# A change to a kernel

A Trainium2 kernel in Tile. Each change is traced through the code before it is run; then its result is given, and at the end why.

## The inputs

From the reference program:

~~~python
D_MODEL = 1024
BATCH = 1
SEQ = 1024
DEPTH = 1
DEC_BATCH = 8
DEC_SEQ = 8
PAST_LEN = 8192
PAGE_SIZE = 128
SGU_WIDTH = D_MODEL
SGU_GROUPS = 4
SGU_CHUNK = 128
MLSTM_WIDTH = D_MODEL
MLSTM_HEADS = 4
MLSTM_DK = MLSTM_WIDTH // MLSTM_HEADS
MLSTM_DV = MLSTM_WIDTH // MLSTM_HEADS
MLSTM_CHUNK = 128
POOL_WIDTH = D_MODEL
POOL_WINDOWS = (2, 4, 8, 16)
POOL_GROUPS = 4
POOL_BUF = 15
N_BRANCH = 3
EPS = 1e-6
IN_SIZES = (N_BRANCH * D_MODEL, SGU_WIDTH, SGU_WIDTH, SGU_WIDTH,
            MLSTM_WIDTH, MLSTM_WIDTH, MLSTM_WIDTH, MLSTM_WIDTH, MLSTM_WIDTH,
            MLSTM_HEADS, MLSTM_HEADS, POOL_WIDTH, POOL_WIDTH)
N_IN = sum(IN_SIZES)
kernel_name = "gated_sgu_mlstm_pool_decoder_step"
_first_inputs = setup_inputs
_narrow_inputs = setup_inputs
~~~

The reference program's inputs, by name, type and shape:

~~~text
x_prompt: float32 [1, 1024, 1024]
x_sample: float32 [8, 8, 1024]
c_prompt: float32 [1, 1024]
c_sample: float32 [8, 1024]
state_mlstm_C: float32 [1, 8, 4, 256, 256]
state_mlstm_n: float32 [1, 8, 4, 256]
state_mlstm_m: float32 [1, 8, 4]
state_pool: float32 [1, 8, 15, 1024]
w_mod: float32 [1, 1024, 3072]
b_mod: float32 [1, 3072]
norm_g: float32 [1, 1024]
w_in: float32 [1, 1024, 13320]
b_if: float32 [1, 8]
sgu_ln_g: float32 [1, 1024]
sgu_ln_b: float32 [1, 1024]
w_sgu: float32 [1, 4, 128, 128]
b_sgu: float32 [1, 4, 128]
mlstm_norm_g: float32 [1, 1024]
w_pool: float32 [1, 4, 256, 256]
pool_scale: float32 [1, 1024]
w_br_a: float32 [1, 1024, 1024]
w_br_b: float32 [1, 1024, 1024]
w_br_c: float32 [1, 1024, 1024]
w_out: float32 [1, 1024, 1024]
final_norm_g: float32 [1024]
~~~

## The kernel

This version passes the check below. Parts that the changes do not touch are left out, as marked.

~~~python
import numpy as np
import concourse.bacc as bacc
import concourse.bass as bass
import concourse.tile as tile
from concourse import mybir
from concourse.bass_utils import run_bass_kernel_spmd
F32 = mybir.dt.float32
F32R = mybir.dt.float32r
AF = mybir.ActivationFunctionType
ALU = mybir.AluOpType
PSUM = bass.MemoryType.PSUM
DRAM = bass.MemoryType.DRAM
D = 1024
TP = 1024
NB = 8
TS = 64
T = TP + TS
NH = 4
KT = 8
EPS = 1e-6
NEG = -1e30
GROUPS = ((0, 364), (364, 362), (726, 362))
# ... lines 23 to 25 left out
QK = 2
NQ = KT // QK
PW = 264
class Stream:
# ... lines 30 to 36 left out
    def add(self, src, cols=256):
# ... lines 38 to 42 left out
    def load(self):
        if self.nload >= len(self.loads):
            return
        ent = self.loads[self.nload]
        p, q, _ = ent
        t = self.kb.wraw.tile([128, QK, PW], F32, tag="raw", name=f"raw{self.nload}")
        self.kb.nc.sync.dma_start(t[:, :, : p["cols"]], p["src"][:, q * QK : (q + 1) * QK, :])
        ent[2] = t
        self.nload += 1
    def step(self):
        if self.nprep >= len(self.loads):
            return
        while self.nload < min(self.nprep + self.ahead, len(self.loads)):
            self.load()
        p, q, t = self.loads[self.nprep]
        kb = self.kb
        n = p["cols"]
        if p["hi"] is None:
            p["hi"] = kb.wsp.tile([128, KT, PW], F32R, tag="whi", name=f"whi{self.nprep}")
            p["lo"] = kb.wsp.tile([128, KT, PW], F32R, tag="wlo", name=f"wlo{self.nprep}")
        sl = slice(q * QK, (q + 1) * QK)
        hi = p["hi"][:, sl, :n]
        kb.A.copy(hi, t[:, :, :n])
        kb.V.tensor_tensor(out=p["lo"][:, sl, :n], in0=t[:, :, :n], in1=hi.bitcast(F32), op=ALU.subtract)
        p["done"] += 1
        self.loads[self.nprep][2] = None
        self.nprep += 1
        while self.nload < min(self.nprep + self.ahead, len(self.loads)):
            self.load()
    def need(self, p):
        while p["done"] < NQ:
            self.step()
# ... lines 75 to 77 left out
class Builder:
    def __init__(self, tc, ins, outs):
# ... lines 80 to 83 left out
        self.V = tc.nc.vector
        self.A = tc.nc.scalar
        self.G = tc.nc.gpsimd
        self.PE = tc.nc.tensor
# ... lines 88 to 90 left out
    def nm(self, s):
        self.uid += 1
        return f"{s}_{self.uid}"
    def slot(self, shape, dt=F32, name="s"):
        n = int(np.prod(shape[1:]))
        assert n <= SW, shape
        t = self.slots.tile([128, SW], dt, tag="s", name=self.nm(name))
        v = t[: shape[0], :n]
        if len(shape) == 3:
            v = v.rearrange("p (a b) -> p a b", b=shape[2])
        elif len(shape) == 4:
            v = v.rearrange("p (a b c) -> p a b c", b=shape[2], c=shape[3])
        return v
    def ps(self):
        return self.psum.tile([128, 512], F32, tag="ps", name=self.nm("ps"))
    def const(self, shape, name, dt=F32):
        return self.consts.tile(shape, dt, name=name)
    def cload(self, key, shape=None, src=None):
        src = self.i[key] if src is None else src
        t = self.const(list(shape or src.shape), "c_" + key)
        self.S.dma_start(t, src)
        return t
    def split(self, src, hi, lo):
        self.A.copy(hi, src)
        self.V.tensor_tensor(out=lo, in0=src, in1=hi.bitcast(F32), op=ALU.subtract)
# ... lines 116 to 120 left out
        self.G.tensor_tensor(out=y, in0=x, in1=self.mhalf[:p, :n], op=ALU.pow)
    def rsqrt_end(self, y, x, t):
        self.V.scalar_tensor_tensor(out=t, in0=y, scalar=-0.5, in1=x, op0=ALU.mult, op1=ALU.mult)
        self.V.tensor_tensor(out=t, in0=t, in1=y, op=ALU.mult)
        self.V.scalar_tensor_tensor(out=y, in0=t, scalar=1.5, in1=y, op0=ALU.add, op1=ALU.mult)
    def tick(self, n=1):
        for _ in range(n):
            while self.side:
# ... lines 129 to 131 left out
                except StopIteration:
                    self.side.pop(0)
            else:
                return
    def drain(self):
        while self.side:
            self.tick()
    def prep_some(self, panel, u, total):
        want = -(-NQ * (u + 2) // max(1, total - 1))
        nxt = self.st.queue.index(panel) + 1
        if nxt < len(self.st.queue):
            p = self.st.queue[nxt]
            while p["done"] < min(NQ, want):
                self.st.step()
    def b_panel(self, panel, acts, evac, nk=KT, kouter=False, hook=None):
        self.st.need(panel)
        hi, lo = panel["hi"], panel["lo"]
        units = [(f, g) for f in range(2) for g in range(3)]
        def mms(ps, f, g, k):
            g0, n = GROUPS[g]
            ah, al = acts[k]
            fs = slice(f * 128, f * 128 + 128)
            trip = ((hi, ah), (hi, al), (lo, ah))
            for j, (w, a) in enumerate(trip):
                self.PE.matmul(ps[:, :n], w[:, k, fs], a[:, g0 : g0 + n],
                               start=(k == 0 and j == 0), stop=(k == nk - 1 and j == 2))
        if kouter:
            pss = [self.ps() for _ in units]
            for k in range(nk):
                if hook is not None:
                    hook(k)
                for (f, g), p in zip(units, pss):
                    mms(p, f, g, k)
                self.prep_some(panel, k, nk)
            for (f, g), p in zip(units, pss):
                evac(f, g, p[:, : GROUPS[g][1]])
            return
        for u, (f, g) in enumerate(units):
            p = self.ps()
            for k in range(nk):
                mms(p, f, g, k)
            evac(f, g, p[:, : GROUPS[g][1]])
            self.prep_some(panel, u, len(units))
            self.tick()
    def a_panel(self, panel, acts, stack, evac, cols=256):
        self.st.need(panel)
        hi, lo = panel["hi"], panel["lo"]
        for t in range(9):
            p = self.ps()
            if t < 8:
                ts = slice(t * 128, t * 128 + 128)
                for k in range(KT):
                    ah, al = acts[k]
                    for j, (a, w) in enumerate(((ah, hi), (ah, lo), (al, hi))):
                        self.PE.matmul(p[:, :cols], a[:, ts], w[:, k, :cols],
                                       start=(k == 0 and j == 0), stop=(k == KT - 1 and j == 2))
                evac(t, p[:, :cols])
            else:
                for k in range(KT):
                    for j, w in enumerate((hi, lo)):
                        self.PE.matmul(p[:, :cols], stack[:, k, :], w[:, k, :cols],
                                       start=(k == 0 and j == 0), stop=(k == KT - 1 and j == 1))
                r = self.tmp.tile([64, PW], F32, tag="smp", name=self.nm("smp"), bufs=2)
                self.A.copy(r[:, :cols], p[64:128, :cols])
                self.V.tensor_tensor(out=r[:, :cols], in0=r[:, :cols], in1=p[0:64, :cols], op=ALU.add)
                evac(t, r[:, :cols])
            self.prep_some(panel, t, 9)
            self.tick()
    def build(self):
        tc = self.tc
        with (
            tc.tile_pool(name="consts", bufs=1) as self.consts,
            tc.tile_pool(name="wraw", bufs=5) as self.wraw,
            tc.tile_pool(name="wsp", bufs=2) as self.wsp,
            tc.tile_pool(name="tmp", bufs=3) as self.tmp,
            tc.tile_pool(name="slots", bufs=33) as self.slots,
            tc.tile_pool(name="psum", bufs=8, space=PSUM) as self.psum,
            tc.tile_pool(name="dram", bufs=1, space=DRAM) as self.dram,
# ... lines 210 to 214 left out
    def body(self):
        i = self.i
        self.st = st = Stream(self)
        pan = {}
        order = (["q"], ["va"], ["k"], ["v"], ["zb"], ["ob"])
        for (nm_,) in order:
            for n in range(4):
                g = nm_ == "zb" and n == 0
                src = i["w_zb0"] if g else i["w_in"][self.PANEL[nm_] + n]
                pan[nm_, n] = st.add(src, 264 if g else 256)
        for n in range(4):
            for nm_ in ("p", "zc"):
                pan[nm_, n] = st.add(i["w_in"][self.PANEL[nm_] + n])
        for n in range(4):
            for nm_ in ("u", "za"):
                pan[nm_, n] = st.add(i["w_in"][self.PANEL[nm_] + n])
        for n in range(12):
            pan["mg", n] = st.add(i["w_in"][self.PANEL["mg"] + n])
        for x in (2, 0, 1):
            for n in range(4):
                pan["br", x, n] = st.add(i["w_br"][x * 4 + n])
        for n in range(4):
            pan["out", n] = st.add(i["w_out"][n])
        self.pan = pan
        self.qd = self.dtile([8, 128, T], "qd")
# ... lines 240 to 244 left out
        self.yd = {x: [self.dtile([128, T], f"yd{x}_{f}") for f in range(8)] for x in (0, 2)}
# ... lines 246 to 253 left out
        self.merge_gates()
        self.finish()
    def start(self):
        i, V, A, G, PE, S = self.i, self.V, self.A, self.G, self.PE, self.S
        cT = self.cload("cT")
        raws, xs = {}, []
        def ssload(k):
            if k < KT:
                raws[k] = [self.slot([128, 4, 256], name="ss") for _ in range(2)]
                for j in range(2):
                    S.dma_start(raws[k][j], i["w_ms"][k, j])
        def xload():
            k = len(xs)
            x = self.slot([128, T], name="x")
# ... lines 268 to 291 stand in the diff
        self.mhalf = self.const([128, 16], "mhalf")
        G.memset(self.mhalf, -0.5)
        ones = self.const([128, 1], "ones")
        G.memset(ones, 1.0)
        self.scs = self.slot([128, KT, 64], F32R, name="scs")
        V.tensor_copy(self.scs, zero.unsqueeze(1).to_broadcast([128, KT, 64]))
        sc = self.const([128, KT, 9], "sc")
        A.activation(sc, cT, AF.Tanh, scale=0.5)
        V.scalar_tensor_tensor(out=sc, in0=sc, scalar=1.0, in1=cT, op0=ALU.add, op1=ALU.mult)
# ... lines 301 to 329 stand in the diff
                for j in range(2):
# ... lines 331 to 372 stand in the diff
            V.tensor_scalar(ms[:, :8], p[:, :8], 1.0 / D, EPS, ALU.mult, ALU.add)
            V.tensor_scalar(ms[:64, 8:9], p[:64, 8:9], 1.0 / D, EPS, ALU.mult, ALU.add)
            self.rsqrt(rs, ms, rt)
        def rms_rows():
            for b in range(3):
                p = self.ps()
                n = 0
                for t in range(4 * b, min(9, 4 * b + 4)):
                    m = 128 if t < 8 else 64
                    PE.matmul(p[:, n : n + m], rs[:m, t : t + 1].to_broadcast([m, 128]), self.ident[:m, :m],
# ... lines 383 to 477 stand in the diff
        def evac(f, g, ps):
            g0, w = GROUPS[g]
            if g == 0:
                st[f] = self.slot([128, T], name="row")
            if scale is None:
                self.A.copy(st[f][:, g0 : g0 + w], ps)
            else:
                self.A.mul(st[f][:, g0 : g0 + w], ps, scale)
            if g == 2:
                self.G.dma_start(dst[2 * n + f], st.pop(f))
        return evac
    def gen_gate(self):
        i, V, S, PE = self.i, self.V, self.S, self.PE
        row = self.slot([9, D], name="gate")
        bm = self.slot([9, D], name="bgate")
        S.dma_start(bm, i["bmodg"].partition_broadcast(9))
        yield
        for n in range(4):
            w = []
            for j in range(2):
                raw = self.slot([128, 4, 256], name="wg")
                S.dma_start(raw, i["w_mg"][n][:, j * 4 : j * 4 + 4, :])
                w.append([raw, self.slot([128, 4, 256], F32R, name="wgh"), self.slot([128, 4, 256], F32R, name="wgl")])
            yield
            for j in range(2):
                self.split(*w[j])
                yield
            p = self.ps()
            for k in range(KT):
                for j in (1, 2):
                    PE.matmul(p[:64, :256], self.scs[:, k, :], w[k // 4][j][:, k % 4, :],
                              start=(k == 0 and j == 1), stop=(k == KT - 1 and j == 2))
            r = row[:, n * 256 : n * 256 + 256]
            self.A.copy(r, p[32:41, :256])
            V.tensor_tensor(out=r, in0=r, in1=p[0:9, :256], op=ALU.add)
            V.tensor_tensor(out=r, in0=r, in1=bm[:, n * 256 : n * 256 + 256], op=ALU.add)
            yield
        V.tensor_scalar(row, row, 0.5, None, ALU.mult)
        self.G.dma_start(self.gated, row)
        yield
    def inputs_of_mixers(self):
        i, V, A, G, S = self.i, self.V, self.A, self.G, self.S
        sg = self.slot([128, 2, NH, 128], name="sgc")
        self.w_sguT, self.bsgu = sg[:, 0], sg[:, 1]
        S.dma_start(self.w_sguT, i["w_sguT"])
        self.w_sguS = self.cload("w_sguS")
        cm = self.slot([128, 128], name="keep")
        S.dma_start(cm, i["keep"])
        cms = self.slot([64, 64], name="keepS")
        S.dma_start(cms, i["keepS"])
        S.dma_start(self.bsgu, i["b_sgu"].partition_broadcast(128))
        self.maskp = self.cload("maskp")
        self.masks = self.cload("masks")
        self.bmask = self.cload("bmask")
        self.bif = self.cload("b_ifT")
        self.sm0 = self.cload("state_mT")
        self.n0 = self.cload("state_nT")
        self.ngc = self.cload("mnorm_gT")
# ... lines 536 to 542 stand in the diff
            V.tensor_tensor(out=self.w_sguS[:, g, :], in0=self.w_sguS[:, g, :], in1=cms, op=ALU.mult)
        V.tensor_scalar(self.bsgu, self.bsgu, 0.5, None, ALU.mult)
        V.tensor_scalar(self.ngc, self.ngc, 0.5, None, ALU.mult)
        V.tensor_scalar(self.psc, self.psc, 0.5, None, ALU.mult)
        self.va = [self.slot([128, D], name="va") for _ in range(9)]
        for n in range(4):
            def evac(t, src, n=n):
                m = src.shape[0]
                A.activation(self.va[t][:m, n * 256 : n * 256 + 256], src, AF.Gelu_apprx_tanh)
            self.a_panel(self.pan["va", n], self.h, self.hs, evac)
        self.drain()
        self.side = [self.gen_ln(), self.gen_sgu()]
        for n in range(4):
            self.b_panel(self.pan["k", n], self.h, self.evac_rows(n, self.kd, 0.0625))
        for n in range(4):
            self.a_panel(self.pan["v", n], self.h, self.hs, self.evac_tok(n, self.vd, "copy"))
        self.drain()
        self.gsb = self.const([128, 9, 8], "gsb")
        for n in range(4):
            if n == 1:
                self.side = [self.gen_gates()]
            self.a_panel(self.pan["zb", n], self.h, self.hs, self.evac_tok(n, self.zd, "silu"),
                         cols=264 if n == 0 else 256)
        for n in range(4):
            self.a_panel(self.pan["ob", n], self.h, self.hs, self.evac_tok(n, self.od, "tanh"))
        self.drain()
    def evac_tok(self, n, dst, kind):
        V, A = self.V, self.A
        st = {}
        def evac(t, src):
            m = src.shape[0]
            if t % 4 == 0:
                st[0] = self.slot([128, 4, 256], name="tok")
            out = st[0][:m, t % 4, :]
            v = src[:, :256]
            if kind == "copy":
                if m == 64:
                    V.tensor_copy(out, v)
                else:
                    A.copy(out, v)
            elif kind == "tanh":
                A.activation(out, v, AF.Tanh, scale=0.5)
            else:
                th = self.tmp.tile([128, 364], F32, tag="tt", name=self.nm("th"), bufs=4)
                A.activation(th[:m, :256], v, AF.Tanh, scale=0.5)
                V.scalar_tensor_tensor(out=out, in0=th[:m, :256], scalar=1.0, in1=v, op0=ALU.add, op1=ALU.mult)
                if src.shape[1] > 256:
                    A.copy(self.gsb[:m, t, :], src[:, 256:264])
            cs = slice(n * 256, n * 256 + 256)
            if t == 8:
                self.G.dma_start(dst[TP:T, cs], out)
            elif t % 4 == 3:
                r0 = (t - 3) * 128
                self.G.dma_start(dst[r0 : r0 + 512, cs].rearrange("(c p) f -> p c f", p=128), st[0])
        return evac
    def gen_ln(self):
        i, V, G, S = self.i, self.V, self.G, self.S
# ... lines 600 to 603 left out
        mv = self.const([128, 9, 2], "ln_mv")
        var = self.const([128, 9], "ln_var")
        rs = self.const([128, 9], "ln_rs")
        rt = self.const([128, 9], "ln_rt")
        V.memset(mv, 1.0)
        for t in range(9):
            m = 128 if t < 8 else 64
            b6 = self.tmp.tile([128, 2, 6], F32, tag="b6", name=self.nm("b6"))
# ... lines 612 to 618 left out
        for t in range(9):
            m = 128 if t < 8 else 64
            a = self.va[t][:m]
            V.tensor_scalar(a, a, mv[:m, t, 0:1], rs[:m, t : t + 1], ALU.subtract, ALU.mult)
# ... lines 623 to 627 left out
    def gen_sgu(self):
        V, G, PE = self.V, self.G, self.PE
        for f in range(8):
            g = f // 2
            fs = slice(f * 128, f * 128 + 128)
            s = self.slot([128, T], name="s")
            for b in range(3):
                p = self.ps()
                if b < 2:
                    for j in range(4):
                        PE.matmul(p[:, j * 128 : j * 128 + 128], self.va[b * 4 + j][:, fs], self.w_sguT[:, g, :],
                                  start=True, stop=True)
                    V.scalar_tensor_tensor(
                        out=s[:, b * 512 : b * 512 + 512].rearrange("p (c t) -> p c t", t=128),
                        in0=p.rearrange("p (c t) -> p c t", t=128), scalar=0.5,
                        in1=self.bsgu[:, g, :].unsqueeze(1).to_broadcast([128, 4, 128]), op0=ALU.mult, op1=ALU.add)
                else:
                    PE.matmul(p[:, :64], self.va[8][:64, fs], self.w_sguS[:, g, :], start=True, stop=True)
                    V.scalar_tensor_tensor(
                        out=s[:, TP:T].rearrange("p (c t) -> p c t", t=8),
                        in0=p[:, :64].rearrange("p (c t) -> p c t", t=8), scalar=0.5,
                        in1=self.bsgu[:, g, 0:8].unsqueeze(1).to_broadcast([128, 8, 8]), op0=ALU.mult, op1=ALU.add)
# ... lines 650 to 652 left out
    def gen_gates(self):
        i, V, A, G, PE, S = self.i, self.V, self.A, self.G, self.PE, self.S
        row = lambda nm_: self.slot([NH, T], name=nm_)
        kp, ng = row("kp"), row("ngr")
        S.dma_start(kp, i["rst"])
        S.dma_start(ng, i["rstneg"])
        ir, fr = row("ir"), row("fr")
        for which, dst in ((0, ir), (1, fr)):
            for b in range(3):
                p = self.ps()
                n = 0
                for t in range(b * 4, min(9, b * 4 + 4)):
                    m = 128 if t < 8 else 64
                    PE.transpose(p[:NH, n : n + m], self.gsb[:m, t, which * 4 : which * 4 + 4], self.ident[:m, :m])
# ... lines 667 to 669 left out
        ab = row("ab")
        V.scalar_tensor_tensor(out=ab, in0=fr, scalar=-1.0, in1=fr, op0=ALU.mult, op1=ALU.max)
        A.activation(ab, ab, AF.Exp, scale=-1.0)
        yield
        A.activation(ab, ab, AF.Ln, bias=1.0)
        V.scalar_tensor_tensor(out=fr, in0=fr, scalar=0.0, in1=ab, op0=ALU.min, op1=ALU.subtract)
# ... lines 676 to 679 left out
        V.tensor_tensor(out=ir, in0=ir, in1=b, op=ALU.subtract)
# ... lines 681 to 684 left out
        mc = self.const([NH, 17], "mc")
        mo = self.const([NH, 8], "mo")
        me = self.const([NH, 16], "me")
        dec = self.const([NH, 16], "dec")
        mns = self.const([NH, 8], "mns")
        V.memset(mc, 0.0)
        V.tensor_tensor_scan(mo, cm[:, 127:TP:128], b[:, 127:TP:128], 0.0, ALU.max, ALU.add)
# ... lines 692 to 695 left out
        parts = ((0, 8, 128, 0), (TP, 8, 8, 8))
# ... lines 697 to 699 left out
        def col(r, p):
            o, c, l, j = p
            return r[:, j : j + c].unsqueeze(2).to_broadcast([NH, c, l])
# ... lines 703 to 706 left out
        V.tensor_copy(me[:, 0:8], m[:, 127:TP:128])
        V.tensor_copy(me[:, 8:16], m[:, TP + 7 : T : 8])
        V.tensor_tensor(out=dec, in0=mc[:, :16], in1=me, op=ALU.subtract)
        A.activation(dec, dec, AF.Exp)
        G.dma_start(self.decd, dec)
        V.tensor_tensor(out=mns, in0=me[:, 8:16], in1=b[:, TP + 7 : T : 8], op=ALU.add)
# ... lines 713 to 715 left out
        for p in parts:
            V.tensor_tensor(out=view(wi, p), in0=col(mc, p), in1=view(m, p), op=ALU.subtract)
# ... lines 718 to 720 left out
        V.tensor_tensor(out=b, in0=b, in1=m, op=ALU.add)
        A.activation(b, b, AF.Exp, scale=-1.0)
# ... lines 723 to 729 left out
        for p in parts:
            V.tensor_tensor(out=view(we, p), in0=view(ir, p), in1=col(me, p), op=ALU.subtract)
        A.activation(we, we, AF.Exp)
        yield
        self.cols = self.const([128, 3, 9, NH], "cols")
        pc = self.ps()
        for q, r in enumerate((ir, b, we)):
# ... lines 737 to 742 left out
        pv = pc[:, :108].rearrange("p (q t h) -> p q t h", t=9, h=NH)
# ... lines 744 to 749 left out
    def pool_branch(self):
        i, V, A, G, S = self.i, self.V, self.A, self.G, self.S
        npp = self.const([128, 8, PB], "npp")
        nps = self.slot([128, 8, 8, PB], name="nps")
        for g in range(4):
# ... lines 755 to 760 left out
            def evac_p(f, gr, ps, g=g, pbs=pbs, pss=pss):
                g0, n = GROUPS[gr]
# ... lines 763 to 775 left out
            def gen_pool(g=g, w=w, pbs=pbs, pss=pss, gates=gates, wsl=wsl):
                pooled = {}
                for f in range(2):
                    pb, sb = pbs[f], pss[f]
                    cur, cs = pb, sb
                    bufs = [self.slot([128, 16 + TP], name="pa") for _ in range(2 if w > 2 else 1)]
# ... lines 782 to 805 left out
                    hi = self.slot([128, T], F32R, name="phi")
                    lo = self.slot([128, T], F32R, name="plo")
# ... lines 808 to 810 left out
                for f in range(2):
                    for gr in range(3):
                        g0, n = GROUPS[gr]
                        p = self.ps()
                        fs = slice(f * 128, f * 128 + 128)
                        for k in range(2):
                            ah, al = pooled[k]
# ... lines 818 to 830 left out
            def evac_z(f, gr, ps, g=g, gates=gates):
                g0, n = GROUPS[gr]
# ... lines 833 to 838 left out
    def merge_gates(self):
        V, A, G, S = self.V, self.A, self.G, self.S
        self.side += [self.gen_prompt(), self.gen_sample()]
        for n in range(4):
# ... lines 843 to 845 left out
            def evac_u(f, g, ps):
                g0, w = GROUPS[g]
# ... lines 848 to 851 left out
            def evac_za(f, g, ps, n=n):
                g0, w = GROUPS[g]
# ... lines 854 to 863 left out
        for n in range(12):
            st = {}
            def evac(f, g, ps, n=n):
                g0, w = GROUPS[g]
# ... lines 868 to 881 left out
        for _ in range(3):
            self.prep_tile(x)
    def prep_tile(self, x):
# ... lines 885 to 887 left out
        raw = self.slot([128, T], name="yraw")
        self.S.dma_start(raw, self.ybd[k] if x == 1 else self.yd[x][k])
        hi = self.slot([128, T], F32R, name="yhi")
        lo = self.slot([128, T], F32R, name="ylo")
        self.split(raw, hi, lo)
        self.acts[x].append((hi, lo))
    def free_and_prep(self, cur, x):
        def hook(k):
            if k > 1:
                self.prep_tile(x)
        return hook
    def lstm_tail(self, c, m, t1, st6, den, zb):
        V, G = self.V, self.G
        sm = self.tmp.tile([128, 8, NH], F32, tag="lsm", name=self.nm("lsm"), bufs=2)
# ... lines 902 to 905 left out
        V.tensor_tensor(out=r, in0=den[:m], in1=self.cols[:m, 1, c, :], op=ALU.max)
        V.reciprocal(r, r)
        V.tensor_tensor(out=v, in0=r, in1=r, op=ALU.mult)
        V.tensor_tensor(out=v, in0=v, in1=mv[:m, :, 1], op=ALU.mult)
        V.tensor_scalar(v, v, EPS, None, ALU.add)
        self.rsqrt(rs, v, rt)
        V.tensor_tensor(out=rs, in0=rs, in1=r, op=ALU.mult)
# ... lines 913 to 915 left out
        V.tensor_tensor(out=t1[:m], in0=t1[:m], in1=zb[:m], op=ALU.mult)
        yield
    def lstm_out(self, m, t1, t0):
        V, G, PE = self.V, self.G, self.PE
        tf = t1.rearrange("p h e -> p (h e)")
        yb = self.slot([128, 8, 128], name="yb")
        for j in range(2):
            p = self.ps()
            pv = p.rearrange("p (f t) -> p f t", t=128)
# ... lines 925 to 930 left out
    def weights_rows(self, c, m, t0, mask):
        rb = self.slot([128, 2, NH, m], name="rb")
# ... lines 933 to 935 left out
    def gen_prompt(self):
        V, A, G, PE, S = self.V, self.A, self.G, self.PE, self.S
# ... lines 938 to 953 left out
        nxt = loads(0)
        yield
        for c in range(8):
            q, k, rb = nxt
# ... lines 958 to 983 left out
            if c < 7:
                nxt = loads(c + 1)
# ... lines 986 to 1027 left out
    def gen_sample(self):
        i, V, A, G, PE, S = self.i, self.V, self.A, self.G, self.PE, self.S
# ... lines 1030 to 1033 left out
        rb = self.weights_rows(c, m, t0, self.masks)
# ... lines 1035 to 1039 left out
        V.tensor_tensor(out=rb[:m, 0], in0=rb[:m, 0], in1=self.masks.unsqueeze(1).to_broadcast([m, NH, m]), op=ALU.add)
# ... lines 1041 to 1051 left out
        V.tensor_tensor(out=E[:, 1], in0=p[:m, : NH * m].rearrange("p (h t) -> p h t", t=m), in1=E[:, 0], op=ALU.mult)
# ... lines 1053 to 1089 left out
        den = self.tmp.tile([128, NH], F32, tag="den", name=self.nm("den"), bufs=2)
        no = self.const([128, NH, 8, 2], "no")
        qz = [self.slot([128, SW], F32R, name="qz") for _ in range(2)]
        for d in range(2):
            G.tensor_copy(qz[d].rearrange("p (a b) -> p a b", b=64), self.zero.unsqueeze(1).to_broadcast([128, 17, 64]))
        yield
        pair, spl, kms, pns = {}, {}, {}, {}
        def load(n):
            if n >= 16:
                return
            h, b2 = divmod(n, 4)
            Ct = pair[n] = self.slot([128, 2, 2, 258], name="C0")
            for b in range(2):
                S.dma_start(Ct[:, b, :, 0:256], i["state_C"][2 * b2 + b, h].rearrange("(d p) e -> p d e", p=128))
            G.tensor_copy(Ct[:, :, :, 256], self.n0[:, h, 2 * b2 : 2 * b2 + 2, :])
            G.memset(Ct[:, :, :, 257:258], 0.0)
        def head(h):
# ... lines 1107 to 1113 left out
            km = kms[h] = [self.slot([96, 4, 256], F32R, name="km") for _ in range(2)]
            for b in range(8):
                V.tensor_scalar(km[b // 4][:, b % 4, :], kst[b // 4][:, h, :].bitcast(F32), self.bmask[:, b % 4 : b % 4 + 1], None, ALU.mult)
        def parts(x):
# ... lines 1118 to 1120 left out
            self.split(pair[x // 2][:, x % 2], Cs[:, 0], Cs[:, 1])
        def finish_head(h):
            pn = pns.pop(h)
            r = t1[:, h, :]
            V.tensor_tensor(out=r, in0=r, in1=pn[0:64, :258], op=ALU.add)
            u = self.tmp.tile([64, PW], F32, tag="smp", name=self.nm("smp"), bufs=2)
            A.copy(u[:, :258], pn[64:128, :258])
            V.tensor_tensor(out=r, in0=r, in1=u[:, :258], op=ALU.add)
            A.activation(den[:m, h : h + 1], t1[:, h, 256:257], AF.Abs, scale=2.0)
        load(0)
        load(1)
# ... lines 1132 to 1135 left out
        for x in range(32):
            h, bb = divmod(x, 8)
            Ct, Cs = pair[x // 2][:, bb % 2], spl.pop(x)
            if bb == 0:
                pns[h] = self.ps()
            for d in range(2):
                for j in range(2):
                    PE.matmul(pns[h][:, :258], qz[d][:, bb * 128 : bb * 128 + 128], Cs[:, j, d, :],
                              start=(bb == 0 and d == 0 and j == 0), stop=(bb == 7 and d == 1 and j == 1))
            pu = []
            for d in range(2):
                p = self.ps()
                PE.matmul(p[:, :258], kms[h][bb // 4][:, bb % 4, d * 128 : d * 128 + 128], vst[bb // 4][:, h, :],
                          start=True, stop=True)
                pu.append(p)
# ... lines 1151 to 1155 left out
            if bb % 2:
                G.tensor_copy(no[:, h, bb - 1 : bb + 1, :], pair.pop(x // 2)[:, :, :, 256])
                load(x // 2 + 2)
            if bb == 7:
                kms.pop(h)
# ... lines 1161 to 1177 left out
    def finish(self):
        i, V, A, G, S = self.i, self.V, self.A, self.G, self.S
# ... lines 1180 to 1183 left out
        for xi, x in enumerate((2, 0, 1)):
            if x == 1:
                self.drain()
            for n in range(4):
                mg = {}
                def evac(f, g, ps, x=x, xi=xi, n=n):
                    g0, w = GROUPS[g]
# ... lines 1191 to 1196 left out
                    m = mg[f][:, g0 : g0 + w]
                    d = merged[ft][:, g0 : g0 + w]
# ... lines 1199 to 1203 left out
                    if xi == 2 and g == 2:
                        hi = self.slot([128, T], F32R, name="mhi")
                        lo = self.slot([128, T], F32R, name="mlo")
                        self.split(merged.pop(ft), hi, lo)
                        mh[ft] = (hi, lo)
                acts = self.acts[x]
                if n < 3 or xi == 2:
                    self.b_panel(self.pan["br", x, n], acts, evac)
                else:
                    y = (2, 0, 1)[xi + 1]
                    if y == 1:
                        self.drain()
                    self.prep_y(y)
                    self.b_panel(self.pan["br", x, n], acts, evac, kouter=True, hook=self.free_and_prep(acts, y))
                    while len(self.acts[y]) < KT:
# ... lines 1219 to 1221 left out
        acts = [mh[k] for k in range(KT)]
        mstack = self.slot([128, KT, 128], F32R, name="mstack")
        for k in range(KT):
            A.copy(mstack[:, k, 0:64], acts[k][0][:, TP:].bitcast(F32))
            A.copy(mstack[:, k, 64:128], acts[k][1][:, TP:].bitcast(F32))
# ... lines 1227 to 1234 left out
        for t in range(9):
# ... lines 1236 to 1238 left out
            xo.append(r)
        ssq = self.const([128, 9, 4], "ssq")
        fin = self.const([128, 9, 4], "fin")
        def final(t, stage):
# ... lines 1243 to 1248 left out
            elif stage == 1:
# ... lines 1250 to 1253 left out
        for n in range(4):
            cs = slice(n * 256, n * 256 + 256)
            def evac(t, src, n=n, cs=cs):
                m = src.shape[0]
                gt = gp if t < 8 else gs
                tt = self.tmp.tile([128, 364], F32, tag="tt", name=self.nm("tt"), bufs=4)
                V.tensor_tensor(out=tt[:m, :256], in0=gt[:m, cs], in1=src, op=ALU.mult)
                V.tensor_tensor(out=xo[t][:m, cs], in0=xo[t][:m, cs], in1=tt[:m, :256], op=ALU.add)
                t2 = self.tmp.tile([128, 364], F32, tag="tt", name=self.nm("tt"), bufs=4)
                A.activation(t2[:m, :256], xo[t][:m, cs], AF.Square, accum_out=ssq[:m, t, n : n + 1])
                if n == 3:
                    for stage in (2, 1, 0):
                        if 0 <= t - stage:
                            final(t - stage, stage)
            self.a_panel(self.pan["out", n], acts, mstack, evac)
        final(7, 2)
        final(8, 1)
        final(8, 2)
_BLOCKS = (("mg", 0, 12), ("u", 3072, 4), ("va", 4096, 4), ("za", 5120, 4), ("q", 6144, 4), ("k", 7168, 4),
           ("v", 8192, 4), ("ob", 9216, 4), ("zb", 10240, 4), ("p", 11272, 4), ("zc", 12296, 4))
_PANEL = {}
_n = 0
for _name, _c0, _cnt in _BLOCKS:
# ... lines 1277 to 1282 stand in the diff
    L = {}
    tok = np.concatenate([a["x_prompt"][0], a["x_sample"].reshape(TS, D)], 0)
    L["x_tok"] = tok
    L["xT"] = tok.T.reshape(8, 128, T)
    c = np.concatenate([a["c_prompt"], a["c_sample"]], 0)
    L["cT"] = c.T.reshape(8, 128, 9).transpose(1, 0, 2)
    wm = a["w_mod"][0]
    L["w_ms"] = wm[:, :2048].reshape(2, 4, 128, 2, 8, 128).transpose(4, 0, 2, 1, 3, 5).reshape(8, 2, 128, 4, 256)
    sel = np.zeros((64, 9), f)
    sel[np.arange(9), np.arange(9)] = 1.0
    sel[32 + np.arange(9), np.arange(9)] = 1.0
    L["sel"] = sel
    def panels(w):
        n = w.shape[1] // 256
# ... lines 1297 to 1304 left out
    L["w_in"] = panels(np.concatenate([wi[:, c0 : c0 + 256 * n] for _, c0, n in _BLOCKS], 1))
# ... lines 1306 to 1338 left out
    first[0:TP:128] = True
    first[TP::8] = True
# ... lines 1341 to 1347 left out
def kernel(**inputs):
# ... lines 1349 to 1354 left out
    for n, (k, s) in enumerate(_OUTS.items()):
        outs[k] = nc.dram_tensor(f"out_{n}_dram", s, F32, kind="ExternalOutput").ap()
    with tile.TileContext(nc) as tc:
        Builder(tc, ins, outs).build()
    r = run_bass_kernel_spmd(nc, [arrays], core_ids=[0])
    g = {k: np.asarray(r.results[0][f"out_{n}_dram"]) for n, k in enumerate(_OUTS)}
    return (
        g["y"][:TP].reshape(1, TP, D),
        g["y"][TP:].reshape(NB, 8, D),
# ... lines 1364 to 1373 left out
~~~

## The check

Each version is built for the chip and then run in the instruction-level simulator with its race detector on. The run must end, and the outputs must be finite and agree with the reference within bounds. A version can fail by a data race, a semaphore race, a deadlock, NaN or inf, wrong values, a read of memory that it has not written, or a refusal by the build. The simulator fills memory that was never written with NaN and refuses most reads of bytes that still belong to an earlier tile. Tile gives a tile its slot at its first write; tiles of one tag take their slots in the order in which the code first writes them, while other ready work may be reordered; a deadlock over slots is found when the kernel is built. The race detector takes semaphore waits and drains, with what follows from them, as order. Queue order serves between TensorE's matmuls and transposes, except in the row-tile case below; on another engine it does not order a compute instruction's write after an earlier compute instruction's read, whatever the distance. It also counts as data races, when nothing orders them, two engines on one PSUM bank and 32-partition quadrant, reads included; two matmuls from different row tiles of one tiling mode into one bank and quadrant; and two Pool instructions in which different Q7 cores both read or both write the same 16 partitions, the cores being counted from each operand's start partition. A wait on an engine's compute instruction covers its earlier compute instructions. Most reads of SBUF or PSUM bytes last written under another tensor's name are refused, padding included.

## Change 1, to the kernel above

~~~diff
--- before.py
+++ after.py
@@ -268,24 +268,18 @@
             S.dma_start(x, i["xT"][k])
             xs.append(x)
         ssload(0)
-        xload()
+        sel = self.cload("sel")
         bmod = self.cload("bmodT")
         ng = self.cload("norm_gT")
-        sel = self.cload("sel")
-        self.st.load()
-        ssload(1)
-        xload()
-        xload()
-        self.st.load()
-        ssload(2)
-        xload()
-        xload()
-        self.st.load()
-        ssload(3)
-        xload()
-        xload()
-        self.st.load()
-        xload()
+        nss = 1
+        for what in self.ORDER_DMA:
+            if what == "m":
+                ssload(nss)
+                nss += 1
+            elif what == "x":
+                xload()
+            else:
+                self.st.load()
         self.ident = self.cload("ident")
         zero = self.zero = self.const([128, 64], "zero")
         G.memset(zero, 0.0)
@@ -301,29 +295,23 @@
         V.tensor_scalar(sc, sc, 0.5, None, ALU.mult)
         A.copy(self.scs[:, :, 0:9], sc)
         V.tensor_tensor(out=self.scs[:, :, 32:41], in0=sc, in1=self.scs[:, :, 0:9].bitcast(F32), op=ALU.subtract)
-        V.tensor_scalar(bmod[:, 1, :], bmod[:, 1, :], 1.0, None, ALU.add)
         am = self.const([128, KT, 9], "am")
         sm = self.const([128, KT, 9], "sm")
-        wsp, pmod, xsp = {}, {}, {}
-        acc = self.slot([128, T], name="acc")
-        panel = self.pan["q", 0]
+        xsp, xas = [], {}
+        sqs = []
         smp = slice(TP, T)
         bview = lambda ap: ap.rearrange("p (b j) -> p b j", j=8)
         bcol = lambda ap: ap.unsqueeze(2).to_broadcast([128, 8, 8])
+        wsp, pmod = {}, {}
         def split_mod(k):
-            if k >= KT:
-                return
-            raw = raws.pop(k)
             wsp[k] = []
             for j in range(2):
                 hi = self.slot([128, 4, 256], F32R, name="ssh")
                 lo = self.slot([128, 4, 256], F32R, name="ssl")
-                self.split(raw[j], hi, lo)
+                self.split(raws[k][j], hi, lo)
                 wsp[k].append((hi, lo))
-            ssload(k + 4)
+            raws.pop(k)
         def mul_mod(k):
-            if k >= KT:
-                return
             p = pmod[k] = self.ps()
             w = wsp.pop(k)
             for kk in range(KT):
@@ -331,42 +319,44 @@
                     PE.matmul(p[:64, :256], self.scs[:, kk, :], w[kk // 4][j][:, kk % 4, :],
                               start=(kk == 0 and j == 0), stop=(kk == KT - 1 and j == 1))
         def copy_mod(k):
-            if k < KT:
-                t = self.tmp.tile([64, PW], F32, tag="smp", name=self.nm("smp"), bufs=2)
-                A.copy(t[:, :256], pmod[k][:64, :256])
-                pmod[k] = t
+            t = self.tmp.tile([64, PW], F32, tag="smp", name=self.nm("smp"), bufs=2)
+            A.copy(t[:, :256], pmod[k][:64, :256])
+            pmod[k] = t
         def turn_mod(k):
-            if k >= KT:
-                return
             t = pmod.pop(k)
             p = self.ps()
             for j in range(2):
                 PE.matmul(p[:, j * 16 : j * 16 + 9], t[:, j * 128 : j * 128 + 128], sel, start=True, stop=True)
             V.tensor_scalar(sm[:, k, :], p[:, 0:9], bmod[:, 0, k : k + 1], None, ALU.add)
             V.tensor_scalar(am[:, k, :], p[:, 16:25], bmod[:, 1, k : k + 1], ng[:, k : k + 1], ALU.add, ALU.mult)
+        def scale_x(k):
             x = xs[k]
-            V.tensor_scalar(x[:, :TP], x[:, :TP], am[:, k, 0:1], None, ALU.mult)
-            V.tensor_tensor(out=bview(x[:, smp]), in0=bview(x[:, smp]), in1=bcol(am[:, k, 1:9]), op=ALU.mult)
+            xa = xas[k] = self.slot([128, T], name="xa")
+            V.tensor_scalar(xa[:, :TP], x[:, :TP], am[:, k, 0:1], None, ALU.mult)
+            V.tensor_tensor(out=bview(xa[:, smp]), in0=bview(x[:, smp]), in1=bcol(am[:, k, 1:9]), op=ALU.mult)
             hi = self.slot([128, T], F32R, name="xhi")
             lo = self.slot([128, T], F32R, name="xlo")
-            self.split(x, hi, lo)
-            xsp[k] = (hi, lo)
+            xsp.append((hi, lo))
+            A.copy(hi, xa)
+        def low_x(k):
+            V.tensor_tensor(out=xsp[k][1], in0=xas[k], in1=xsp[k][0].bitcast(F32), op=ALU.subtract)
         def square(k):
-            if k >= KT:
-                return
+            x = xs[k]
+            xs[k] = None
+            sq = self.slot([128, T], name="sq") if k else None
             if k == 0:
-                A.activation(acc, xs[0], AF.Square)
+                sqs.append(self.slot([128, T], name="acc"))
+                A.activation(sqs[0], x, AF.Square)
             else:
-                sq = self.slot([128, T], name="sq")
-                A.activation(sq, xs[k], AF.Square)
-                G.tensor_tensor(out=acc, in0=acc, in1=sq, op=ALU.add)
+                A.activation(sq, x, AF.Square)
+                G.tensor_tensor(out=sqs[0], in0=sqs[0], in1=sq, op=ALU.add)
         rs = self.const([128, 9], "rs")
         rb = self.slot([128, T], name="rb")
         def rms_sum():
             p = self.ps()
             for t in range(9):
                 m = 128 if t < 8 else 64
-                PE.matmul(p[:m, t : t + 1], acc[:, t * 128 : t * 128 + m], ones, start=True, stop=True)
+                PE.matmul(p[:m, t : t + 1], sqs[0][:, t * 128 : t * 128 + m], ones, start=True, stop=True)
             ms = self.const([128, 9], "ms")
             rt = self.const([128, 9], "rt")
             V.memset(ms, 1.0)
@@ -383,95 +373,134 @@
                               start=True, stop=True)
                     n += m
                 A.copy(rb[:, b * 512 : b * 512 + n], p[:, :n])
-        square(0)
-        split_mod(0)
-        mul_mod(0)
-        square(1)
-        split_mod(1)
-        copy_mod(0)
-        turn_mod(0)
-        mul_mod(1)
-        square(2)
-        split_mod(2)
-        sums = [self.ps() for _ in range(6)]
-        self.st.need(panel)
-        hi, lo = panel["hi"], panel["lo"]
-        def mms(k, us):
-            for u in us:
-                f, (g0, n) = u // 3, GROUPS[u % 3]
-                fs = slice(f * 128, f * 128 + 128)
-                ah, al = xsp[k]
-                for j, (w, a) in enumerate(((hi, ah), (hi, al), (lo, ah))):
-                    PE.matmul(sums[u][:, :n], w[:, k, fs], a[:, g0 : g0 + n],
-                              start=(k == 0 and j == 0), stop=(k == KT - 1 and j == 2))
-        for k in range(KT):
-            copy_mod(k + 1)
-            mms(k, range(0, 3))
-            turn_mod(k + 1)
-            mms(k, range(3, 6))
-            xsp.pop(k)
-            mul_mod(k + 2)
-            split_mod(k + 3)
-            if k == 0:
-                square(3)
-                square(4)
-            if k == 1:
-                square(5)
-                square(6)
-                square(7)
-            if k == 4:
-                rms_sum()
-            if k == 5:
-                rms_rows()
-        ssp = self.const([128, KT, 2, 10], "ssp", F32R)
-        V.tensor_copy(ssp.rearrange("p k j b -> p k (j b)"), zero[:, 0:20].unsqueeze(1).to_broadcast([128, KT, 20]))
-        self.split(sm, ssp[:, :, 0, 0:9], ssp[:, :, 1, 0:9])
-        p = self.ps()
-        for f in range(2):
-            for k in range(KT):
-                for j, w in enumerate((hi, lo)):
-                    PE.matmul(p[:, f * 32 : f * 32 + 20], w[:, k, f * 128 : f * 128 + 128],
-                              ssp[:, k].rearrange("p j b -> p (j b)"),
-                              start=(k == 0 and j == 0), stop=(k == KT - 1 and j == 1))
-        sw = self.const([128, 2, 9], "sw")
-        sl = self.const([128, 2, 9], "sl")
-        pv = p[:, 0:64].rearrange("p (f x) -> p f x", x=32)
-        A.copy(sl, pv[:, :, 10:19])
-        V.tensor_tensor(out=sw, in0=sl, in1=pv[:, :, 0:9], op=ALU.add)
-        rows = [self.slot([128, T], name="row") for _ in range(2)]
-        for u in range(6):
-            f, (g0, n) = u // 3, GROUPS[u % 3]
-            r = rows[f][:, g0 : g0 + n]
-            V.tensor_tensor(out=r, in0=rb[:, g0 : g0 + n], in1=sums[u][:, :n], op=ALU.mult)
-            e = min(TP, g0 + n)
-            A.activation(rows[f][:, g0:e], rows[f][:, g0:e], AF.Identity, bias=sw[:, f, 0:1])
-            if u % 3 == 2:
-                V.tensor_tensor(out=bview(rows[f][:, smp]), in0=bview(rows[f][:, smp]), in1=bcol(sw[:, f, 1:9]), op=ALU.add)
-                G.dma_start(self.qd[f], rows[f])
+        def mms(w, sums, k):
+            ah, al = xsp[k]
+            for part in (0, 1):
+                for u in range(6):
+                    f, (g0, n) = u // 3, GROUPS[u % 3]
+                    fs = slice(f * 128, f * 128 + 128)
+                    for j, (ww, a) in enumerate(((1, al),) if part else ((1, ah), (0, ah))):
+                        PE.matmul(sums[u][:, :n], w["hi" if ww else "lo"][:, k, fs], a[:, g0 : g0 + n],
+                                  start=(k == 0 and part == 0 and j == 0), stop=(k == KT - 1 and part == 1))
         self.h = []
         self.hs = self.slot([128, KT, 128], F32R, name="hstack")
+        def h_scale(k):
+            if k < KT:
+                x = xas[k]
+                (V, G)[k % 2].tensor_tensor(out=x, in0=x, in1=rb, op=ALU.mult)
         def make_h(k):
-            x = xs[k]
-            xs[k] = None
-            V.tensor_tensor(out=x, in0=x, in1=rb, op=ALU.mult)
+            if k >= KT:
+                return
+            x = xas.pop(k)
             V.tensor_tensor(out=bview(x[:, smp]), in0=bview(x[:, smp]), in1=bcol(sm[:, k, 1:9]), op=ALU.add)
             hh = self.slot([128, T], F32R, name="hhi")
             hl = self.slot([128, T], F32R, name="hlo")
             A.activation(hh[:, :TP], x[:, :TP], AF.Identity, bias=sm[:, k, 0:1])
             A.copy(hh[:, smp], x[:, smp])
+            h_scale(k + 2)
             V.scalar_tensor_tensor(out=hl[:, :TP], in0=x[:, :TP], scalar=sm[:, k, 0:1], in1=hh[:, :TP].bitcast(F32),
                                    op0=ALU.add, op1=ALU.subtract)
             V.tensor_tensor(out=hl[:, smp], in0=x[:, smp], in1=hh[:, smp].bitcast(F32), op=ALU.subtract)
             G.tensor_copy(self.hs[:, k, 0:64], hh[:, smp].bitcast(F32))
             G.tensor_copy(self.hs[:, k, 64:128], hl[:, smp].bitcast(F32))
             self.h.append((hh, hl))
-        def hook(k):
-            if k == 0:
-                make_h(0)
-            if k + 1 < KT:
-                make_h(k + 1)
-        self.st.need(self.pan["q", 1])
-        self.b_panel(self.pan["q", 1], self.h, self.evac_rows(1, self.qd), kouter=True, hook=hook)
+        def shift_mm(w):
+            p = self.ps()
+            for k in range(KT):
+                for j in ("hi", "lo"):
+                    PE.matmul(p[:64, :256], self.scs2[:, k, :], w[j][:, k, :256],
+                              start=(k == 0 and j == "hi"), stop=(k == KT - 1 and j == "lo"))
+            t = self.tmp.tile([64, PW], F32, tag="smp", name=self.nm("smp"), bufs=2)
+            A.copy(t[:, :256], p[:64, :256])
+            return t
+        def shift_turn(t):
+            p = self.ps()
+            for j in range(2):
+                PE.matmul(p[:, j * 16 : j * 16 + 9], t[:, j * 128 : j * 128 + 128], sel, start=True, stop=True)
+            sw = self.tmp.tile([128, 2, 9], F32, tag="sw", name=self.nm("sw"), bufs=2)
+            V.tensor_copy(sw, p[:, 0:32].rearrange("p (f x) -> p f x", x=16)[:, :, 0:9])
+            return sw
+        def raw_rows(sums):
+            rows = [self.slot([128, T], name="row") for _ in range(2)]
+            for u in range(6):
+                f, (g0, n) = u // 3, GROUPS[u % 3]
+                if u % 2:
+                    V.tensor_copy(rows[f][:, g0 : g0 + n], sums[u][:, :n])
+                else:
+                    A.copy(rows[f][:, g0 : g0 + n], sums[u][:, :n])
+            return rows
+        def finish_rows(n, rows, sw, f):
+            r = rows[f]
+            G.tensor_tensor(out=r, in0=r, in1=rb, op=ALU.mult)
+            A.activation(r[:, :TP], r[:, :TP], AF.Identity, bias=sw[:, f, 0:1])
+            V.tensor_tensor(out=bview(r[:, smp]), in0=bview(r[:, smp]), in1=bcol(sw[:, f, 1:9]), op=ALU.add)
+            G.dma_start(self.qd[2 * n + f], r)
+        w0, w1 = self.pan["q", 0], self.pan["q", 1]
+        sums = [self.ps() for _ in range(6)]
+        seq = self.ORDER_PE
+        nxt = {"m": 0, "x": 0}
+        todo = list(seq)
+        ready = []
+        def prepare():
+            if not todo:
+                return
+            what = todo.pop(0)
+            k = nxt[what]
+            nxt[what] += 1
+            if what == "m":
+                split_mod(k)
+            else:
+                scale_x(k)
+            ready.append((what, k))
+        prepare()
+        prepare()
+        V.tensor_scalar(bmod[:, 1, :], bmod[:, 1, :], 1.0, None, ALU.add)
+        turned = 0
+        while ready:
+            what, k = ready.pop(0)
+            if what == "m":
+                mul_mod(k)
+                copy_mod(k)
+                if k:
+                    turn_mod(k - 1)
+                    turned = k
+                prepare()
+            else:
+                low_x(k)
+                if turned == KT - 1:
+                    turn_mod(KT - 1)
+                    turned = KT
+                prepare()
+                square(k)
+                if k % 2 == 0:
+                    self.st.step()
+                mms(w0, sums, k)
+        self.scs2 = self.slot([128, KT, 64], F32R, name="scs2")
+        V.tensor_copy(self.scs2, zero.unsqueeze(1).to_broadcast([128, KT, 64]))
+        A.copy(self.scs2[:, :, 0:9], sm)
+        V.tensor_tensor(out=self.scs2[:, :, 32:41], in0=sm, in1=self.scs2[:, :, 0:9].bitcast(F32), op=ALU.subtract)
+        rows = raw_rows(sums)
+        sums = [self.ps() for _ in range(6)]
+        sw = []
+        for k in range(KT):
+            self.st.step() if k < 4 else None
+            mms(w1, sums, k)
+        self.st.need(w1)
+        rms_sum()
+        rms_rows()
+        for w in (w0, w1):
+            sw.append(shift_turn(shift_mm(w)))
+        for f in range(2):
+            finish_rows(0, rows, sw[0], f)
+        rows = raw_rows(sums)
+        for f in range(2):
+            finish_rows(1, rows, sw[1], f)
+        h_scale(0)
+        h_scale(1)
+        for k in range(KT):
+            xsp[k] = None
+            make_h(k)
+        self.b_panel(self.pan["q", 2], self.h, self.evac_rows(2, self.qd))
         self.side = [self.gen_gate()]
     def evac_rows(self, n, dst, scale=None):
         st = {}
@@ -536,7 +565,7 @@
         self.psc = self.cload("pool_scaleT")
         self.invc = self.const([128, NH, 16], "invc")
         S.dma_start(self.invc, i["invcnt"].partition_broadcast(128))
-        for n in range(2, 4):
+        for n in range(3, 4):
             self.b_panel(self.pan["q", n], self.h, self.evac_rows(n, self.qd))
         for g in range(NH):
             V.tensor_tensor(out=self.w_sguT[:, g, :], in0=self.w_sguT[:, g, :], in1=cm, op=ALU.mult)
@@ -1277,6 +1306,8 @@
     _PANEL[_name] = _n
     _n += _cnt
 Builder.PANEL = _PANEL
+Builder.ORDER_DMA = "mmmmmmwxmxwxxwxxwxx"
+Builder.ORDER_PE = "mmmmmmmxmxxxxxxx"
 def _layout(x):
     a = {k: np.asarray(v) for k, v in x.items()}
     f = np.float32
~~~

### Trace

1. Hunks in order.
   - Loads: `sel` moves before `bmod`. `ORDER_DMA` drives `ssload`, `xload` and `st.load` (tags "s", "raw").
   - `split_mod`, `mul_mod` and `copy_mod` lose their guards and the rolling `ssload(k + 4)`.
   - `turn_mod` no longer scales x. `scale_x` and `low_x` write a new slot `xa` plus hi/lo. `square` keeps its sum in `sqs[0]`.
   - The static schedule becomes a `todo`/`ready` loop. `mms` takes two parts over six banks. q1 now also runs from `xsp`.
   - Consts `ssp`, `sw`, `sl` go. New are slot `scs2` and tmp tag "sw", with `shift_mm`, `shift_turn`, `raw_rows`, `finish_rows`, `h_scale`.
   - q2 moves into `start` through the plain `b_panel`. The mixers loop becomes `range(3, 4)`.
   - `ORDER_DMA` and `ORDER_PE` are defined.

2. String counts. `"mmmmmmwxmxwxxwxxwxx"` has 7 m, 4 w, 8 x. With `ssload(0)` this gives raws 0..7, xs 0..7 and 4 raw weight tiles, inside `bufs=5`. `"mmmmmmmxmxxxxxxx"` has 8 m and 8 x. Both sets are complete.

3. Is `am[:, k]` written before `scale_x(k)` reads it? `prepare` runs two items ahead. x0 is item 7, prepared in iteration 5 after `turn_mod(4)`; `am[:, 0]` came in iteration 1. x1 (item 9) is prepared in iteration 7, after `turn_mod(5)`. In iteration 8 (m7), `turn_mod(6)` runs and x2 is prepared. In iteration 9 (x1), `turned == 7` makes `turn_mod(7)` run before `prepare`. x7 is prepared in iteration 13. Every read follows its writer. The `bmod` add of 1.0 precedes the loop, hence every `turn_mod`.

4. Slots of tag "s", 33 of them. `SW` is in a left-out line, but `qz` viewed as 17 x 64 makes it 1088.
   - Loads take 16 raws and 8 x, 24; `scs` makes 25. `split_mod(0)` reaches 29 and frees 2 raws; `split_mod(1)` reaches 31. Each `mul_mod` then frees 4.
   - At x0: 8 x, `scs`, 4 of wsp 7, xa/hi/lo 0, xa/hi 1 and `acc` give 19; x0 is then freed.
   - At x5: 8 xa, 8 hi, 6 lo, 3 x, `acc`, `scs` and a transient `sq` give 28.
   - Afterwards 24 + `acc` + `scs` = 26, `scs2` 27, two rows 29. `rms_sum` ends `acc` and `rb` takes its place, 29. The second rows come after the first pair's DMA.
   - `make_h(0)`: 8 xa, `scs`, `rb`, hh, hl, hs, and at most 14 xsp tiles, 27.
   No first write needs a slot whose release depends on later code, so no slot cycle arises.

5. `self.scs2` stays as an attribute. Could that hold its slot? Releases follow a tile's accessors, and its last one is `shift_mm(w1)`. Nothing is retained.

6. PSUM, 8 banks. In the m phase at most two are live. From x0 on, `sums` holds 6; m7 adds the `mul_mod` bank and the `turn_mod(6)` bank, 8. The second `sums` is first written after `raw_rows(sums)` reads the first six. During w1's six, `rms_sum`, three `rms_rows`, and each `shift_mm`/`shift_turn` rotate through two banks, each evacuated before the next need. No cycle.

7. Accumulation flags in `mms`. Start is set only at k 0, part 0, j 0, which is hi x ah. Then lo x ah follows in that bank, and part 1 adds hi x al. Stop comes at k 7, part 1. Each u owns a bank, so no other start clears its bits: the Trainium skill's PSUM page gives the clear as the bank times the written quadrants. Matmuls complete in program order per its TensorE page. The three products match the former ones.

8. Weights before use. For w0, `step` at x0, x2, x4, x6 prepares quarters 0..3, each covering k = 2q and 2q+1. For w1, steps at k = 0..3 make quarter k, always ahead of the need. `p["hi"]` exists after the first step. Tag "whi" has two bufs: q0 and q1 live together, and q2 is first written in `b_panel`, after `shift_mm(w0)`. `prep_some` for q3 waits on `shift_mm(w1)`, also earlier. Lines 75 to 77 after `need` are left out; nothing printed clears an earlier panel.

9. tmp "smp", two bufs: at `copy_mod(k)`, t of k-1 is still live, and t of k-2 was read by `turn_mod(k-2)`. t7 is turned at x1. `shift_mm` and `shift_turn` alternate. Tag "sw" needs exactly two tiles and has two; its 144 bytes replace roughly 780 bytes of removed consts.

10. `shift_mm` operands. `scs2` is zeroed in full, then 0:9 gets the high part and 32:41 the remainder, so all 64 columns are written. p rows 0..8 are sm_hi times (hi + lo), rows 32..40 sm_lo times the same. `sel` has ones on exactly those rows and sums them. The reads of p at 0:9 and 16:25 in `shift_turn` match the matmul outputs `j * 16 : j * 16 + 9`. No unwritten column is read.

11. Arithmetic. `finish_rows` gives rb * W(xa) + W sm, where h = xa * rb + sm. Row index `2 * n + f` fills `qd` 0..3; q2 and q3 fill 4..7. Every row of `qd` is written once.

12. `h_scale`: 0 and 1 explicitly, then k+2 inside `make_h(k)` for k 0..5, guarded by `k < KT`. Each xa is scaled once, and `xas.pop(k)` comes after its own scaling. Would the in-place product spoil `low_x`? All `low_x` calls precede it, and Tile draws the write-after-read edge. GpSimd handles SBUF operands only here, all starting at partition 0, so each Q7 core keeps its own 16 partitions.

13. Coverage. `rb` is written 512 + 512 + 64 = 1088. `xa` is written `:TP` and `smp`. `rows` are written over 0..1087 by the three groups on ACT and VectorE, in disjoint ranges. `hs` gets both halves for each k. PSUM reads stay on ACT and VectorE, and tile dependencies serialize them against TensorE.

14. `b_panel` without `kouter` now calls `self.tick()` before `self.side` is set in `start`. An initial value can only be in a left-out line of `__init__`, so no failure can be claimed. If the list is empty, `tick` returns at once.

15. Weighing. No printed line gives a fault. The riskiest new access is `shift_mm(w0)`, which reads q0's weights late, while q1 is resident and before q2 claims the buffer. The call order, with `b_panel(self.pan["q", 2], ...)` last, closes it. Next is the slot peak of 31 of 33. The residual risk lies in the left-out initial value of `self.side` and the tail of `need`. The forecast is that the version will pass.

Verdict before the run: it passes the check (chance of passing: 83 in 100).

### Result

The version deadlocked.

~~~text
DeadlockException: Deadlock detected!
Tile raw29_1928 (needed by I-1929, InstDMACopy from kernel.py::49) is waiting for a slot of tag 'raw' of pool 'wraw' (bufs=5); all of that tag's slots are held by raw24_1583, raw25_1615, raw26_1693, raw27_1759, raw28_1896.
Tile wgl_222_1838 (needed by I-1865, InstTensorTensor from kernel.py::115) is waiting for a slot of tag 's' of pool 'slots' (bufs=33); all of that tag's slots are held by bgate_175_1350, gate_174_1349, hhi_145_1012, hhi_147_1022, hhi_149_1032, hhi_151_1042, hhi_153_1052, hhi_155_1062, hhi_157_1072, hhi_159_1081, hlo_146_1013, hlo_148_1023, hlo_150_1033, hlo_152_1043, hlo_154_1053, hlo_156_1063, hlo_158_1073, hlo_160_1082, hstack_27_218, scs_25_206, sgc_169_1285, va_195_1544, va_196_1545, va_197_1546, va_198_1547, va_199_1548, va_200_1549, va_201_1550, va_202_1551, va_203_1552, wg_220_1835, wg_ [cut]
If the tiles on a line above must be live at the same time, raise bufs= for their tag or give some of them another tag.
  line 1388, in kernel: with tile.TileContext(nc) as tc:
~~~

## Trying a fix

Tag "s", 33 slots: the line prints bgate, gate, eight hhi, eight hlo, hstack, scs, sgc and nine va, 30 tiles, and is cut inside the wg names. By numbering the other three are likely wg_220, wgh_221 and wg_223. `self.split` must write wgl_222 before wg_220 can be released, so nothing frees a slot. The raw29 line is likely a consequence. The change runs q2's `b_panel` before `self.side = [self.gen_gate()]`, so its six ticks miss `gen_gate`. Formerly q2 and q3 gave twelve ticks; the last load resumed after va[1] and its matmuls after va[4]. Now q3 gives six: that load comes after va[7], its first split after va[8]. A repair can restore the six ticks; setting `side` before q2's panel does so with q2 still in `start`.

~~~diff
--- before.py
+++ after.py
@@ -501,6 +501,6 @@
             xsp[k] = None
             make_h(k)
+        self.side = [self.gen_gate()]
         self.b_panel(self.pan["q", 2], self.h, self.evac_rows(2, self.qd))
-        self.side = [self.gen_gate()]
     def evac_rows(self, n, dst, scale=None):
         st = {}
~~~

Twelve ticks again precede the va panels, so `gen_gate` reaches its last matmuls after va[4]: 21 standing tiles, five va and at most six weight tiles make 32 of 33. During q2 the sixteen h tiles, hstack, scs, gate, bgate, six weight tiles and two or three rows stay near 29; xa and rb end on earlier instructions. One added PSUM bank at a time fits. What remains is a numeric or race fault that the build failure hid. Chance of passing: 87 in 100.

The patched version passed the check.

The run confirms that q2's six ticks were enough: the slot deadlock is gone and no second fault showed. The patched version was not run on a chip. The patch cures the fault for the check and keeps q2 in `start`; it gives up only a q2 panel free of side work. One resume of the generator per tick rests on left-out lines of `tick`. A `self.drain()` before the `va` tiles would be another place.

## Why change 1 failed

Tiles of one tag take their slots in the order of their first writes, and a slot returns only after its tile's last accessor. A wait is therefore a deadlock when every tile that holds a slot needs, for its release, an instruction that cannot run before the waiting write. A last accessor that is only later in the code may still run first, where nothing, such as data, a slot wait, the order of first writes or a fixed engine order, puts it behind that write. The rule is the check's, and the 33 comes from the `slots` pool. Before the change, twelve ticks ahead of the `va` tiles kept `gen_gate` far enough on; no printed line enforced that distance.

On a chip. The build stops while the instructions are being ordered, so no program exists and nothing reaches a chip.

The trace in hindsight. Step 14 stopped short. It looked at `self.side` only for its initial value and closed with `tick` returning at once. That empty tick was where the head start was lost. Step 4 ended its slot count at `make_h` inside `start`, so its closing claim that no slot cycle arises was false, as was step 15's "No printed line gives a fault". Step 15 then took 31 of 33 as the peak. Step 1 had noted `range(3, 4)`, but step 11 tested it only for `qd` rows.

The printed code was enough to raise the alarm. With one resume per tick, the yields in `gen_gate`, set against one `self.tick()` per unit in `b_panel` and per t in `a_panel`, put the last quarter's first split against nine `va` tiles. That is 21 + 9 + 4 = 34 slots, where the old order gives 21 + 3 + 4 = 28 at the same split.

To carry over. When a change moves a panel across the line that starts a side generator, recount ticks against yields and add up the tag's live tiles where the generator's remaining work now meets later allocations, here `va`.
